# A change to a kernel

A Trainium2 kernel in raw Bass. Each change is traced through the code before it is run; then its result is given, and at the end why.

## The inputs

From the reference program:

~~~python
D_MODEL = 1024
BATCH = 1
SEQ = 256
DEPTH = 2
D_MIX = D_MODEL
GROUP_W = D_MIX // 4
HEAD_DIM = 64
GLA_HEADS = GROUP_W // HEAD_DIM
GLA_GATE_RANK = 16
GLA_GATE_NORMALIZER = 16.0
GLA_CHUNK = 64
FOX_HEADS = GROUP_W // HEAD_DIM
FOX_BLOCK = 128
SSM_HEADS = GROUP_W // HEAD_DIM
SSM_HEAD_DIM = HEAD_DIM
SSM_GROUPS = 2
SSM_STATE = 128
SSM_CONV = 4
SSM_CHUNK = 128
SSM_XBC = GROUP_W + 2 * SSM_GROUPS * SSM_STATE
SC_GROUPS = 4
SC_CONV = 3
D_FF = 2816
EPS = 1e-6
GLA_COLS = 4 * GROUP_W + GLA_GATE_RANK
FOX_COLS = 3 * GROUP_W + FOX_HEADS
SSM_COLS = GROUP_W + SSM_XBC + SSM_HEADS
SC_COLS = 3 * GROUP_W
IN_COLS = GLA_COLS + FOX_COLS + SSM_COLS + SC_COLS
N_MEM = 256
ATT_GROUPS = ((128, 1), (512, 4), (2048, 16))
N_ATT_GROUPS = len(ATT_GROUPS)
ATT_HEADS = 4
ATT_HEAD_DIM = 128
ATT_WIDTH = ATT_HEADS * ATT_HEAD_DIM
Q_BLOCK = 128
HGRN_EXPAND = 128
HGRN_WIDTH = D_MODEL
HGRN_HEADS = HGRN_WIDTH // HGRN_EXPAND
HGRN_CHUNK = 64
X_HEADS = 4
ROPE_THETA = 10000.0
def setup_inputs(seed=0):
    out = dict(first_inputs(seed))
    for name, value in second_inputs(seed + 1).items():
        if name != "x":
            out[name + "_2"] = value
    return out
def setup_inputs(seed=0):
    import zlib
    import numpy as np
    out = dict(_drawn_inputs(seed))
    spreads = {}
    factors = {'ffn1_norm': 2.892,
     'gla_b_gate': 3.411,
     'gla_norm': 7.067,
     'fox_q_norm': 5.343,
     'fox_k_norm': 6.597,
     'fox_out_norm': 4.093,
     'ssm_conv_b': 2.873,
     'ssm_norm': 4.406,
     'sc_out_norm': 4.464,
     'ffn2_norm': 5.26,
     'ffn1_norm_2': 7.552,
     'mix_norm_2': 4.664,
     'hgrn_lower_bounds_2': 3.732,
     'hgrn_head_norm_2': 8.0,
     'xattn_norm_2': 8.0,
     'mem_norm_2': 8.0,
     'ffn2_norm_2': 8.0,
     'final_norm_2': 2.833}
    for name, (base, spread) in spreads.items():
        noise = np.random.default_rng([zlib.crc32(name.encode()), seed]).standard_normal(out[name].shape)
        drawn = base * np.exp(spread * noise) if base else spread * noise
        out[name] = jnp.asarray(drawn.astype(out[name].dtype))
    for name, factor in factors.items():
        out[name] = (out[name] * factor).astype(out[name].dtype)
    return out
~~~

## The kernel

This version passes the check below. Parts that the changes do not touch are left out, as marked.

~~~python
from contextlib import ExitStack
import numpy as np
import concourse.bass as bass
from concourse import mybir
P = 128
T = 256
TT = T // P
D = 1024
KD = D // P
DFF = 2816
NF = DFF // T
DEPTH = 2
EPS = 1e-6
NEG = -1e30
RING = 6
CW = 256
# ... lines 17 to 31 left out
PROJ2 = ([("f", H_F + CW * c, "F", c) for c in range(4)] + [("q", H_Q + CW * c, "F", c) for c in range(4)]
         + [("i", H_I + CW * c, "T", c) for c in range(4)] + [("og", H_O + CW * c, "F", c) for c in range(4)]
         + [p for g in range(4) for p in
            [(("aq", "ak")[r // 6], AW * (r // 6) + CW * (r % 6), "F", r % 6) for r in range(3 * g, 3 * g + 3)]
            + [("av", 2 * AW + CW * g, "T", g)]]
         + [("av", 2 * AW + CW * c, "T", c) for c in (4, 5)])
GATES = [("gb", G_B + CW * c, "F", c) for c in range(4)] + [("ga", G_A + CW * c, "F", c) for c in range(4)]
# ... lines 39 to 42 left out
ROWS1 = [("ffn1_norm", 8), ("mix_norm", 8), ("ffn2_norm", 8), ("gla_b_gate", 2), ("gla_norm", 2),
         ("fox_out_norm", 2), ("ssm_conv_b", 6), ("ssm_norm", 2), ("sc_out_norm", 2),
         ("ssm_conv_w", 24), ("sc_conv_w", 6), ("fox_q_norm", 1), ("fox_k_norm", 1)]
ROWS2 = [("ffn1_norm_2", 8), ("mix_norm_2", 8), ("hgrn_head_norm_2", 8), ("xattn_norm_2", 8),
         ("mem_norm_2", 8), ("ffn2_norm_2", 8)]
def row_starts(rows):
    at, out = 0, {}
    for name, n in rows:
# ... lines 51 to 53 left out
COL1, NROW1 = row_starts(ROWS1)
COL2, NROW2 = row_starts(ROWS2)
LEVELS = [1, 2, 4, 8, 16, 32, 64, 128]
class Step:
    def __init__(self, eng, sem):
        self.eng, self.sem, self.n = eng, sem, 0
# ... lines 60 to 62 left out
    def wait(self):
        if self.n:
            self.eng.wait_ge(self.sem, self.n)
# ... lines 66 to 68 left out
def build(nc, A, out):
    with ExitStack() as ctx:
        def sb(name, shape, dt=F32):
            return ctx.enter_context(nc.sbuf_tensor(name, shape, dt))
        sems = {}
        scope = [ExitStack()]
        def S(name):
            if name not in sems:
                sems[name] = scope[0].enter_context(nc.semaphore(name))
            return sems[name]
        def clear_signals():
            with nc.Block() as block:
                @block.gpsimd
                def _(pool):
# ... lines 83 to 88 left out
        PS = ctx.enter_context(nc.psum_tensor("PS", [P, 8, 512], F32))
        xT = sb("xT", [P, KD, T])
        hT = sb("hT", [P, KD, T])
        ring = sb("ring", [P, RING, KD * CW])
# ... lines 93 to 101 left out
        cols1 = sb("cols1", [P, DEPTH, NROW1])
        cols2 = sb("cols2", [P, DEPTH, NROW2])
# ... lines 104 to 112 left out
        def carve():
            at = [0]
            def take(*shape, at_=None):
                n = int(np.prod(shape))
                a0 = at[0] if at_ is None else at_
                assert a0 + n <= ARENA, (a0, n)
                ap = arena[:, a0:a0 + n]
                if at_ is None:
                    at[0] += n
                if len(shape) == 1:
                    return ap
                names = "abcd"[:len(shape)]
                return ap.rearrange(f"p ({' '.join(names)}) -> p {' '.join(names)}",
                                    **{c: s for c, s in zip(names, shape)})
            take.at = at
            return take
        def bank(b, n=512):
            return PS[:, b, 0:n]
        def bank2(b):
# ... lines 132 to 137 stand in the diff
            dst = ring[:, n % RING, 0:k * w].rearrange("p (k w) -> p k w", k=k)
            sp.dma_start(dst, src).then_inc(S(f"landed{n % RING}"), 16)
        def chunk(n, k, w):
            return ring[:, n % RING, 0:k * w].rearrange("p (k w) -> p k w", k=k)
        def wait_chunk(pe, n, i=0):
            pe.wait_ge(S(f"landed{n % RING}"), 16 * (n // RING + 1) + i * 16)
        def norm_act(act, p, src, ready=None):
            for j in range(4):
                if ready:
                    act.wait_ge(ready, j + 1)
                act.activation(sq[:, 2 * j:2 * j + 2, :], src[:, 2 * j:2 * j + 2, :], ACT.Square)\
                   .then_inc(S(p + "squares"), 1)
            act.wait_ge(S(p + "sums"), 1)
            act.activation(rstd[:], bank(4, T), ACT.Sqrt, scale=1.0 / D, bias=epst[:, 0:1])\
# ... lines 152 to 168 left out
            dve.wait_ge(S(p + "rstd"), 1)
        def scaled_dve(dve, p, dst, src, gain, with_rstd, ready=None):
            for k in range(KD):
                if ready and k % 2 == 0:
                    dve.wait_ge(ready, k // 2 + 1)
                if with_rstd:
                    dve.scalar_tensor_tensor(dst[:, k, :], src[:, k, :], pcol[:, gain + k:gain + k + 1], rstd[:],
                                             ALU.mult, ALU.mult).then_inc(S(p + "in_ready"), 1)
                else:
                    dve.tensor_scalar(dst[:, k, :], src[:, k, :], pcol[:, gain + k:gain + k + 1], None,
                                      ALU.mult).then_inc(S(p + "in_ready"), 1)
        def ffn_sp(sp, c0, wg, wu, wd):
            def cols(w, s):
# ... lines 182 to 189 stand in the diff
                    n = c0 + 2 + 3 * j
                    load_chunk(sp, n, cols(wg, s), (KD, CW), i)
# ... lines 192 to 198 stand in the diff
                for f in range(2):
                    for k in range(KD):
                        if first and f == 0:
                            pe.wait_ge(S(p + "in_ready"), k + 1)
                        m = pe.matmul(bank2(b)[:, f, :], w[:, k, f * P:(f + 1) * P], hT[:, k, :],
                                      start=(k == 0), stop=(k == KD - 1))
                m.then_inc(S("chunk_done"), 1)
            def down(n, b, i, hs, last):
                w = chunk(n, 2, D)
                wait_chunk(pe, n, i)
                pe.wait_ge(S(p + "hidden"), hs)
                for k in range(2):
                    for o in range(KD):
                        m = pe.matmul(bank2(4 + o // 2)[:, o % 2, :], w[:, k, o * P:(o + 1) * P],
                                      h_ff[:, b, k * T:(k + 1) * T],
# ... lines 214 to 221 stand in the diff
                for j in range(2):
                    n = c0 + 2 + 3 * j
                    up(n, 1 - j, i)
                    up(n + 1, 3 - j, i)
                    down(n + 2, j, i, 2 * i + (1 + j), False)
            down(c0 + 3 * NF - 1, 0, 0, NF, True)
        def zero_sums_pe(pe, p):
            pe.wait_ge(S(p + "root"), 1)
            for b in range(4, 8):
                pe.matmul(bank(b, 2), zeros[:], zeros[:, 0:2], start=True, stop=False, skip_group_check=True)
        def ffn_act(act, p, c0):
            def silu(b, n_gs):
                act.wait_ge(S(p + "gate_scaled"), n_gs)
                act.activation(s_sb[:, b, :], g_sc[:, b, :], ACT.Silu).then_inc(S(p + "silu"), 1)
            silu(0, 1)
            with act.Fori(0, (NF - 1) // 2) as i:
                for j in range(2):
                    silu(1 - j, 2 * i + (2 + j))
        def ffn_dve(dve, p, c0):
            def step(b, s, n_done, n_prev_down):
                dve.wait_ge(S("chunk_done"), n_done)
                dve.tensor_tensor(g_sc[:, b, :].rearrange("p (a n) -> p a n", a=2), bank2(b), over(rstd[:], 2),
                                  ALU.mult).then_inc(S(p + "gate_scaled"), 1)
                dve.wait_ge(S("chunk_done"), n_done + 1)
# ... lines 246 to 249 left out
                if n_prev_down is not None:
                    dve.wait_ge(S("chunk_done"), n_prev_down)
                dve.tensor_tensor(h_ff[:, b, :], s_sb[:, b, :], u_sc[:, b, :], ALU.mult)\
                   .then_inc(S(p + "hidden"), 1)
            step(0, 0, RING + c0 + 1, None)
            with dve.Fori(0, (NF - 1) // 2) as i:
                for j in range(2):
                    n = c0 + 2 + 3 * j
                    step(1 - j, 2 * i + (1 + j), i * RING + (RING + n + 1), i * RING + (RING + n))
            dve.wait_ge(S("chunk_done"), RING + c0 + 3 * NF)
# ... lines 260 to 263 left out
        def gemm_sp(sp, c0, srcs, k=KD):
            for n, src in enumerate(srcs):
                load_chunk(sp, c0 + n, src, (k, CW))
        def gemm_pe(pe, c0, layouts, rhs, k_=KD):
            for n, lay in enumerate(layouts):
                w = chunk(c0 + n, k_, CW)
                b = n
                wait_chunk(pe, c0 + n)
# ... lines 272 to 279 left out
                m.then_inc(S("chunk_done"), 1)
        def gemm_pe1(pe, n, b, rhs, lay="F", kn=KD):
            w = chunk(n, kn, CW)
# ... lines 283 to 288 left out
            m.then_inc(S("chunk_done"), 1)
        def residual_dve(dve, p, c0):
            for n in range(4):
                dve.wait_ge(S("chunk_done"), RING + c0 + n + 1)
                x2 = xT[:, 2 * n:2 * n + 2, :]
                dve.tensor_tensor(x2, bank2(n), x2, ALU.add).then_inc(S(p + "x_ready"), 1)
        def colchunks(w, offs, kt=KD):
            return [w[:, o:o + CW].rearrange("(k p) f -> p k f", p=P) for o in offs]
# ... lines 297 to 326 left out
        def soft_dve(dve, st, sf, between):
            U = len(sf.units)
            p = sf.p
            for u in range(U + 2):
                if u < U:
# ... lines 332 to 335 left out
                    if mask is None:
# ... lines 337 to 350 left out
        def soft_act(act, sf, evacs, between):
            U = len(sf.units)
            p = sf.p
            for u in range(U + 2):
                if u < U:
                    n, mask = sf.units[u]["n"], sf.units[u]["mask"]
                    act.wait_ge(S(p + "max"), u + 1)
                    src = sf.area(u, n) if mask is None else soft_w[:, u % 2, 0:n]
                    act.activation(soft_w[:, u % 2, 0:n], src, ACT.Exp, scale=sf.scale, bias=soft_m[:, u % 2, 1:2],
                                   accum_out=soft_m[:, u % 2, 2:3]).then_inc(S(p + "exp"), 1)
                between(u)
                if 1 <= u <= U:
                    v = u - 1
                    n = sf.units[v]["n"]
                    act.wait_ge(S(p + "turn"), v + 1)
                    if v >= 2:
                        act.wait_ge(S(p + "pv"), v - 1)
                    act.activation(soft_t[:, v % 2, 0:n], sf.area(v, n), ACT.Copy).then_inc(S(p + "turned"), 1)
                if u >= 2 and (u - 2) in evacs:
# ... lines 370 to 377 stand in the diff
        def ffn_dve_all(dve, p, c0, gain, ready):
            scaled_dve(dve, p, hT, xT, gain, False, ready)
            norm_dve(dve, p)
            ffn_dve(dve, p, c0)
        def halves(ap, m):
            v = ap.rearrange("p a t -> p (a t)").rearrange("p (b h m) -> p b h m", h=2, m=m)
            return v[:, :, 0, :], v[:, :, 1, :]
        def last_of(first, m):
            return first[:, :, m - 1:m].broadcast_to([P, first.shape[1], m])
        def apply_scores(pe, b, h, v, a):
            po, ct = 64 * (h % 2), h // 2
            o = bank2(b)[po:po + 64, ct, :]
            pe.matmul(o, v[:, 0, 64 * h:64 * h + 64], a[:, 0:T], start=True, stop=False, skip_group_check=True)
            return pe.matmul(o[:, P:T], v[:, 1, 64 * h:64 * h + 64], a[:, T:T + P], start=False, stop=True,
                             skip_group_check=True)
        def head_norm(dve, st, root, src, ors, gain, tile, gate):
            dve.wait_ge(S(root), 1)
            st.then(dve.reciprocal(ors, ors))
            for c in range(2):
                m = dve.scalar_tensor_tensor(mix[:, tile + c, :], src[:, c, :], pcol[:, gain + c:gain + c + 1],
                                             ors[:, c, :], ALU.mult, ALU.mult)
                if gate is not None:
                    st.then(m)
                    m = dve.tensor_tensor(mix[:, tile + c, :], mix[:, tile + c, :], gate[:, c, :], ALU.mult)
            m.then_inc(S("mix_done"), 1)
# ... lines 403 to 428 stand in the diff
                for m, v in ((ident, 0.0), (ones64, 0.0), (upper, 1.0), (neg_causal, 0.0), (ones, 1.0),
                             (zeros, 0.0), (epst, EPS)):
                    st.then(pool.memset(m[:], v))
                for c in range(2):
                    st.then(pool.memset(ones64[64 * c:64 * c + 64, 64 * c:64 * c + 64], 1.0))
                for c in (0, 2):
                    u = upper[:, c * P:(c + 1) * P]
                    st.then(pool.affine_select(out=u, in_=u, compare_op=ALU.is_ge, fill=0.0, base=0,
                                               pattern=[[1, P]], channel_multiplier=-1))
                u = neg_causal[:, P:2 * P]
                st.then(pool.affine_select(out=u, in_=u, compare_op=ALU.is_ge, fill=NEG, base=0, pattern=[[-1, P]],
                                           channel_multiplier=1))
                pool.affine_select(out=ident[:], in_=ident[:], compare_op=ALU.not_equal, fill=1.0, base=0,
                                   pattern=[[-1, P]], channel_multiplier=1).then_inc(S("masks"), 1)
            @block.tensor
            def _(pe):
# ... lines 445 to 451 left out
                pe.wait_ge(S("rows"), 16 * 2 * (len(ROWS1) + 2 + len(ROWS2)))
                for l in range(DEPTH):
                    pe.transpose(PS[:, 4, l * NROW1:(l + 1) * NROW1], rows_in[0:NROW1, l, :], ident[0:NROW1, 0:NROW1])
                    m = pe.transpose(PS[:, 5, l * NROW2:(l + 1) * NROW2], rows_in[0:NROW2, 2 + l, :],
# ... lines 456 to 458 left out
            def _(dve):
# ... lines 460 to 468 left out
        gq, gk, gg, fq, fk, sz, db, dc, dv = (take(2, T) for _ in range(9))
        gv, fv = take(2, T), take(2, T)
        PAD = 4
        xp, Bp, Cp, cp = (take(2, PAD + T) for _ in range(4))
        xs, Bc, Cc, cc = (take(2, T) for _ in range(4))
# ... lines 474 to 492 left out
        (s_o, s_q, s_r), (g_o, g_q, g_r), (c_q, c_r), (f_o, f_q, f_r) = (
            [take(2, T) for _ in range(n)] for n in (3, 3, 2, 3))
        Fq, Fk = take(2, T), take(2, T)
        with nc.Fori(0, DEPTH) as layer:
            W = {n: A[n][layer] for n in ("ffn1_w_gate", "ffn1_w_up", "ffn1_w_down", "ffn2_w_gate", "ffn2_w_up",
                                          "ffn2_w_down", "w_in", "w_out", "gla_w_gate_up")}
            c_ffn1, c_proj = 0, 3 * NF
            c_out = c_proj + len(PROJ1)
            c_ffn2 = c_out + 4
# ... lines 502 to 514 left out
                        return m
                    def pv(pe, w, h=h, t=t, po=po, ct=ct):
                        o = bank2(3)[po:po + 64, ct, t * P:(t + 1) * P]
                        for j in range(t + 1):
                            m = pe.matmul(o, fv[:, j, 64 * h:64 * h + 64], w[:, j * P:(j + 1) * P],
                                          start=(j == 0), stop=(j == t), skip_group_check=True)
                        return m
                    fox_units.append({"n": P * (t + 1), "mask": neg_causal[:, P * (1 - t):2 * P],
                                      "score": score, "pv": pv})
            fox = Soft("fox_", fox_units, 1.0)
            with nc.Block() as block:
                @block.sync
                def _(sp):
                    ffn_sp(sp, c_ffn1, W["ffn1_w_gate"], W["ffn1_w_up"], W["ffn1_w_down"])
# ... lines 529 to 534 stand in the diff
                    for a in (xp, Bp, Cp, cp):
                        pool.memset(a[:, :, 0:PAD], 0.0).then_inc(S("pool_zero"), 1)
# ... lines 537 to 543 stand in the diff
                        pe.wait_ge(S("mix_in_ready"), k + 1)
                        m = pe.matmul(PS[0:16, 5, 0:T], wsm[:, k, 0:16], hT[:, k, :], start=(k == 0),
                                      stop=(k == KD - 1))
                    m.then_inc(S("lr_psum"), 1)
                    for t in range(2):
                        for k in range(KD):
                            m = pe.matmul(PS[:, 6, 8 * t:8 * t + 8], hT[:, k, t * P:(t + 1) * P], wsm[:, k, 16:24],
                                          start=(k == 0), stop=(k == KD - 1))
                    m.then_inc(S("tok_psum"), 1)
                    def proj(n0, n1):
                        for n in range(n0, n1):
                            if n >= 2:
                                pe.wait_ge(S("proj_out"), n - 1)
                            gemm_pe1(pe, c_proj + n, n % 2, hT, PROJ1[n][2])
# ... lines 558 to 651 left out
                    soft_pe(pe, fox, {}, between)
                    pe.wait_ge(S("fox_sq"), 1)
                    pe.matmul(bank(4), ones64[:], f_q, start=True, stop=True).then_inc(S("fox_sum"), 1)
                    for last in range(2):
                        pe.wait_ge(S("mix_done"), (3, 4)[last])
                        for n in range(4):
                            if not last:
                                wait_chunk(pe, c_out + n)
                            w = chunk(c_out + n, KD, CW)
                            for f in range(2):
                                for k in ((0, 1, 4, 5, 6, 7), (2, 3))[last]:
                                    if n == 3 and f == 0 and k == 0:
                                        pe.wait_ge(S("fox_o_out"), 1)
                                    m = pe.matmul(bank2(n)[:, f, :], w[:, k, f * P:(f + 1) * P], mix[:, k, :],
# ... lines 666 to 672 stand in the diff
                    for o, n, at in ((A_LR, 16, 0), (B_F, 4, 16), (C_DT, 4, 20)):
                        act.dma_start(wsm[:, :, at:at + n], W["w_in"][:, o:o + n]
                                       .rearrange("(k p) f -> p k f", p=P)).then_inc(S("small"), 16)
                    act.dma_start(wgu[0:16, :], W["gla_w_gate_up"]).then_inc(S("small"), 16)
                    for t in range(2):
                        for name, at in (("fox_b_forget", 0), ("ssm_dt_bias", 4)):
                            act.dma_start(tb[:, t, at:at + 4], A[name][layer].partition_broadcast(P))\
                                .then_inc(S("small"), 16)
                    act.dma_start(tD, A["ssm_D"][layer].partition_broadcast(P)).then_inc(S("small"), 16)
                    act.dma_start(tA, A["ssm_A_log"][layer].partition_broadcast(P)).then_inc(S("small"), 16)
                    ffn_act_all(act, "ffn1_", c_ffn1, None)
                    norm_act(act, "mix_", xT, S("ffn1_x_ready"))
                    pads = {"xs": xp, "B": Bp, "C": Cp}
                    dst = {"a_q": gq, "a_k": gk, "a_v": gv, "b_q": fq, "b_k": fk, "b_v": fv, "d_c": dc, "d_v": dv,
                           "d_b": db, "a_g": gg, "c_z": sz}
                    def out_of_bank(n0, n1):
                        for n in range(n0, n1):
                            name = PROJ1[n][0]
                            act.wait_ge(S("chunk_done"), RING + c_proj + n + 1)
# ... lines 692 to 719 left out
                    for c in range(2):
                        g = act.activation(zg[:, c, :], bank2(7)[:, c, :], ACT.Identity,
                                           bias=pcol[:, COL1["gla_b_gate"] + c:COL1["gla_b_gate"] + c + 1])
# ... lines 723 to 733 left out
                    for c in range(6):
                        act.wait_ge(S("conv_acc"), c + 1)
                        a = (xs, Bc, Cc)[c // 2][:, c % 2, :]
                        act.activation(a, a, ACT.Silu, bias=pcol[:, COL1["ssm_conv_b"] + c:COL1["ssm_conv_b"] + c + 1])\
# ... lines 738 to 783 left out
                    ffn_act_all(act, "ffn2_", c_ffn2, S("mixo_x_ready"))
                @block.vector
                def _(dve):
                    st = Step(dve, S("dve_step"))
                    dve.tensor_copy(pcol[:, 0:NROW1].unsqueeze(1), cols1[:, bass.ds(layer, 1), :])\
                       .then_inc(S("cols"), 1)
                    dve.wait_ge(S("cols"), 1)
                    ffn_dve_all(dve, "ffn1_", c_ffn1, COL1["ffn1_norm"], None)
                    norm_dve(dve, "mix_")
                    scaled_dve(dve, "mix_", hT, xT, COL1["mix_norm"], True)
# ... lines 794 to 817 left out
                    for m in (1, 2, 4, 8, 16, 32):
                        first, second = halves(za, m)
                        st.then(dve.tensor_tensor(second, second, last_of(first, m), ALU.add))
                    first, second = halves(za, 64)
                    k64 = K64.rearrange("p a b n -> p (a b) n")
                    dve.tensor_tensor(k64, last_of(first, 64), first, ALU.subtract).then_inc(S("gla_pref"), 1)
                    def conv(c):
                        src = (xp, Bp, Cp)[c // 2][:, c % 2, :]
                        dst = (xs, Bc, Cc)[c // 2][:, c % 2, :]
                        dve.wait_ge(S("proj_out"), 2 + c // 2)
                        w0 = COL1["ssm_conv_w"] + c
                        st.then(dve.tensor_scalar(dst, src[:, PAD:PAD + T], pcol[:, w0 + 18:w0 + 19], None, ALU.mult))
                        for j in range(3):
                            m = dve.scalar_tensor_tensor(dst, src[:, PAD - 3 + j:PAD - 3 + j + T],
# ... lines 832 to 838 left out
                    st.then(dve.tensor_tensor(second, second, last_of(first, 64), ALU.add))
# ... lines 840 to 893 left out
                    for c, (a, r, g) in enumerate(((fq, Fq, "fox_q_norm"), (fk, Fk, "fox_k_norm"))):
                        st.then(dve.reciprocal(r, r))
                        m = dve.scalar_tensor_tensor(a, a, pcol[:, COL1[g]:COL1[g] + 1], r, ALU.mult, ALU.mult)
# ... lines 897 to 908 left out
                    head_norm(dve, st, "ssd_root", s_o, s_r, COL1["ssm_norm"], 4, None)
                    def between(u):
                        if u == 1:
                            head_norm(dve, st, "gla_root", g_o, g_r, COL1["gla_norm"], 0, gg)
                        if u == 2:
# ... lines 914 to 916 left out
                            for c in range(2):
                                w0 = COL1["sc_conv_w"] + c
# ... lines 919 to 925 left out
                        if u == 6:
                            head_norm(dve, st, "sc_root", db, c_r, COL1["sc_out_norm"], 6, None)
                    soft_dve(dve, st, fox, between)
                    head_norm(dve, st, "fox_root", f_o, f_r, COL1["fox_out_norm"], 2, None)
                    residual_dve(dve, "mixo_", c_out)
                    ffn_dve_all(dve, "ffn2_", c_ffn2, COL1["ffn2_norm"], S("mixo_x_ready"))
# ... lines 932 to 957 left out
        memn, kx, qx, ox = (take(KD, T) for _ in range(4))
        vx = take(2, D)
        with nc.Block() as block:
            min_ = hT[:].rearrange("p k t -> p (k t)").rearrange("p (a n) -> p a n", a=TT)
            posi = work[:, 0:T].bitcast(I32)
            ang, nf, rr = work[:, T:2 * T], work[:, 2 * T:3 * T], work[:, 3 * T:4 * T]
            ni = work[:, 4 * T:5 * T].bitcast(I32)
            iot = work[:, 5 * T:6 * T].bitcast(I32)
            low = work[:, 6 * T:7 * T].bitcast(I32)
            invf = work[:, 7 * T:7 * T + 1]
            lbm = work[:, 8 * T:8 * T + 8]
            @block.sync
            def _(sp):
                sp.dma_start(min_, A["mem_2"][0].rearrange("(a p) n -> p a n", p=P)).then_inc(S("mem_in"), 16)
                sp.dma_start(posi, A["positions_2"][0].partition_broadcast(P)).then_inc(S("rope_in"), 16)
                sp.dma_start(invf, A["inv_freq"].rearrange("(p a) -> p a", a=1)).then_inc(S("rope_in"), 16)
# ... lines 974 to 979 stand in the diff
                pool.iota(iot, pattern=[[-1, T]], base=384, channel_multiplier=1).then_inc(S("iota"), 1)
                st.then(pool.memset(lmask, 0.0))
                for c in range(2):
                    q = slice(64 * c, 64 * c + 64)
                    st.then(pool.affine_select(out=lmask[q, 0, :], in_=lmask[q, 0, :], compare_op=ALU.not_equal,
                                               fill=1.0, base=0, pattern=[[-1, 64]], channel_multiplier=1))
                    for l in range(6):
                        m = 1 << l
                        v = lmask[q, l + 1, :].rearrange("p (b h m) -> p b h m", h=2, m=m)[:, :, 1, :]
                        st.then(pool.memset(v, 1.0))
                        st.then(pool.affine_select(out=v, in_=v, compare_op=ALU.is_ge, fill=0.0, base=0,
                                                   pattern=[[-2 * m, 32 // m], [0, m]], channel_multiplier=1))
                        st.then(pool.affine_select(out=v, in_=v, compare_op=ALU.is_ge, fill=0.0, base=m - 1,
# ... lines 993 to 1003 left out
            def _(pe):
# ... lines 1005 to 1010 left out
                pe.wait_ge(S("rows"), 32)
# ... lines 1012 to 1014 left out
            def _(act):
# ... lines 1016 to 1022 left out
            def _(dve):
# ... lines 1024 to 1061 left out
        with nc.Fori(0, DEPTH) as layer:
            W = {n: A[n + "_2"][layer] for n in ("ffn1_w_gu", "ffn1_w_down", "ffn2_w_gu", "ffn2_w_down", "w_in",
                                                 "w_att_branch", "w_hgrn_branch", "w_mix_out", "xattn_wq",
                                                 "xattn_wkv", "xattn_wo")}
            c_ffn1, c_proj = 0, 3 * NF
# ... lines 1067 to 1072 left out
            c_ffn2 = c_xo + 4
            idx = {(name, c): n for n, (name, _, _, c) in enumerate(PROJ2)}
            evens = [CW * c for c in range(4)]
# ... lines 1076 to 1113 left out
                        return m
                    x_units.append({"n": T, "mask": None, "score": score, "pv": pv})
            xatt = Soft("xat_", x_units, 1.0 / 16.0)
            with nc.Block() as block:
                @block.sync
                def _(sp):
                    def ffn(c0, p):
                        ffn_sp(sp, c0, W[p + "_w_gu"][:, 0:DFF], W[p + "_w_gu"][:, DFF:2 * DFF], W[p + "_w_down"])
                    ffn(c_ffn1, "ffn1")
                    gemm_sp(sp, c_proj, colchunks(W["w_in"], [o for _, o, _, _ in PROJ2 + GATES]))
                    gemm_sp(sp, c_hg, colchunks(W["w_hgrn_branch"], evens))
                    gemm_sp(sp, c_att, colchunks(W["w_att_branch"], evens), 4)
                    gemm_sp(sp, c_mix, colchunks(W["w_mix_out"], evens))
                    gemm_sp(sp, c_cross, [colchunks(W["xattn_wq"] if m == "q" else W["xattn_wkv"],
# ... lines 1128 to 1133 stand in the diff
                def proj_pe(pe, n0, n1):
                    for n in range(n0, n1):
                        w = chunk(c_proj + n, KD, CW)
                        wait_chunk(pe, c_proj + n)
                        if n >= 2:
                            pe.wait_ge(S("proj_out"), n - 1)
                        for f in range(2):
                            for k in range(KD):
                                if n == 0 and f == 0:
                                    pe.wait_ge(S("mix_in_ready"), k + 1)
                                a, b = ((w[:, k, f * P:(f + 1) * P], hT[:, k, :]) if PROJ2[n][2] == "F" else
                                        (hT[:, k, f * P:(f + 1) * P], w[:, k, :]))
                                m = pe.matmul(bank2(n % 2)[:, f, :], a, b, start=(k == 0), stop=(k == KD - 1))
                        m.then_inc(S("chunk_done"), 1)
# ... lines 1148 to 1154 stand in the diff
                        h, t, hl, b = u // 2, u % 2, u // 2 % 2, 4 + u % 2
                        if u >= 2:
                            pe.wait_ge(S("hg_masked"), u - 1)
                        for c in range(2):
                            o = t * P + 64 * c
                            for l in range(7):
                                ks, qs = ((hk[:, h, o:o + 64], hq[:, h, o:o + 64]) if l == 0 else
                                          (X[:, l - 1, hl, o:o + 64], X[:, l - 1, hl, o:o + 64]))
                                pe.matmul(PS[64 * c:64 * c + 64, b, 64 * l:64 * l + 64], ks, qs, start=True,
                                          stop=True, skip_group_check=True)
                        o = t * P
                        m = pe.matmul(PS[0:64, b, 448:512], X[:, 6, hl, o:o + 64], X[:, 6, hl, o + 64:o + P],
                                      start=True, stop=True, skip_group_check=True)
                        if t == 1:
# ... lines 1169 to 1231 left out
                        else:
                            pe.wait_ge(S("cross_out"), n - 1)
                        gemm_pe1(pe, c_cross + n, n % 2, hT if m == "q" else memn, "T" if m == "v" else "F")
                    def cross_fill(u):
                        if u in CROSS_FILL:
                            cross_pe(CROSS_FILL[u])
                    pe.wait_ge(S("mem_in_ready"), 8)
                    cross_pe(0)
                    norm_pe(pe, "xa_")
                    for n in range(1, CROSS_AHEAD):
                        if CROSS[n] == ("q", 0):
                            pe.wait_ge(S("xa_in_ready"), 8)
                        cross_pe(n)
# ... lines 1245 to 1251 stand in the diff
                        src = bank2(n % 2)
                        act.wait_ge(S("chunk_done"), RING + c_proj + n + 1)
                        if name in ("aq", "ak"):
                            r = c + (6 if name == "ak" else 0)
                            if r >= 2:
                                act.wait_ge(S("rope"), r - 1)
                            act.activation(rp[:, r % 2, 0], src, ACT.Copy)
                            act.activation(rp[0:64, r % 2, 1], src[64:128], ACT.Copy, scale=-1.0)
                            m = act.activation(rp[64:128, r % 2, 1], src[0:64], ACT.Copy)
                        elif name in ("i", "av"):
                            m = act.activation({"i": hv, "av": av}[name][:, :, CW * c:CW * (c + 1)], src, ACT.Copy)
                        else:
                            dst, f, s = {"f": (hP, ACT.Sigmoid, 1.0), "q": (hq, ACT.Copy, float(P) ** -0.5),
                                         "og": (hog, ACT.Silu, 1.0)}[name]
                            m = act.activation(dst[:, 2 * c:2 * c + 2, :], src, f, scale=s)
                        m.then_inc(S("proj_out"), 1)
                @block.scalar
                def _(act):
                    st = Step(act, S("act_step"))
                    ffn_act_all(act, "ffn1_", c_ffn1, None)
# ... lines 1272 to 1311 left out
                    def gates(u):
                        if 1 <= u < 9:
                            n = u - 1
                            act.wait_ge(S("chunk_done"), RING + c_gate + n + 1)
# ... lines 1316 to 1318 left out
                    def cross_act(n):
                        m, c = CROSS[n]
                        act.wait_ge(S("chunk_done"), RING + c_cross + n + 1)
                        dst = vx[:, :, CW * c:CW * (c + 1)] if m == "v" else (kx, qx)[m == "q"][:, 2 * c:2 * c + 2, :]
# ... lines 1323 to 1331 left out
                    ffn_act_all(act, "ffn2_", c_ffn2, S("xo_x_ready"))
# ... lines 1333 to 1341 left out
                def _(dve):
                    st = Step(dve, S("dve_step"))
                    dve.tensor_copy(pcol[:, 0:NROW2].unsqueeze(1), cols2[:, bass.ds(layer, 1), :])\
                       .then_inc(S("cols"), 1)
                    dve.wait_ge(S("cols"), 1)
                    st.then(dve.tensor_copy(lbc[:, 0:1, :], lb01[:, bass.ds(layer, 1), :]))
                    st.then(dve.tensor_scalar(lbc[:, 1, :], lbc[:, 0, :], -1.0, 1.0, ALU.mult, ALU.add))
                    ffn_dve_all(dve, "ffn1_", c_ffn1, COL2["ffn1_norm_2"], None)
                    norm_dve(dve, "mix_")
                    scaled_dve(dve, "mix_", hT, xT, COL2["mix_norm_2"], True)
# ... lines 1352 to 1362 left out
                    def before(g):
# ... lines 1364 to 1366 left out
                        for l, m in enumerate(LEVELS):
                            first, second = halves(pr, m)
                            xf, xs_ = halves(X[:, l], m)
                            dve.tensor_tensor(xf, last_of(first, m), first, ALU.subtract)
                            dve.tensor_copy(xs_, second).then_inc(S("pre"), 1)
                            dve.wait_ge(S("pre"), 8 * g + l + 1)
                            if m < P:
                                st.then(dve.tensor_tensor(second, second, last_of(first, m), ALU.add))
                    def decayed(g):
                        for l, m in enumerate(LEVELS):
# ... lines 1377 to 1408 left out
                    def hg_output(u):
# ... lines 1410 to 1412 left out
                        elif u == 1:
                            for k in range(KD):
                                gc = COL2["hgrn_head_norm_2"] + k
# ... lines 1416 to 1418 left out
                        elif u == 2:
# ... lines 1420 to 1422 left out
                    for k in range(KD):
                        gc = COL2["mem_norm_2"] + k
# ... lines 1425 to 1427 left out
                    for n in range(8):
                        dve.wait_ge(S("chunk_done"), RING + c_hg + n + 1)
# ... lines 1430 to 1435 left out
                            dve.wait_ge(S("branch_out"), n)
                            st.then(dve.tensor_tensor(brt, bank2(n % 2), sgA[:, 2 * c:2 * c + 2, :], ALU.mult))
                            dve.tensor_tensor(m2, m2, brt, ALU.add).then_inc(S("branch_out"), 1)
                    residual_dve(dve, "mixo_", c_mix)
                    norm_dve(dve, "xa_")
                    scaled_dve(dve, "xa_", hT, xT, COL2["xattn_norm_2"], True)
                    soft_dve(dve, st, xatt, lambda u: None)
                    residual_dve(dve, "xo_", c_xo)
                    ffn_dve_all(dve, "ffn2_", c_ffn2, COL2["ffn2_norm_2"], S("xo_x_ready"))
            clear_signals()
        end_part()
        with nc.Block() as block:
            rows = sq[:].rearrange("p k t -> p (k t)").rearrange("p (a n) -> p a n", a=TT)
# ... lines 1449 to 1454 stand in the diff
            @block.scalar
            def _(act):
                norm_act(act, "fin_", xT)
            @block.tensor
            def _(pe):
                pe.wait_ge(S("rows"), 16)
                pe.transpose(bank(0, 8), prow[0:8, :], ident[0:8, 0:8]).then_inc(S("cols_turn"), 1)
                norm_pe(pe, "fin_")
                for a in range(TT):
                    for k in range(KD):
                        if a == 0:
                            pe.wait_ge(S("fin_in_ready"), k + 1)
                        m = pe.transpose(PS[:, 2 * a + k // 4, (k % 4) * P:(k % 4 + 1) * P],
# ... lines 1468 to 1471 left out
            def _(dve):
                dve.wait_ge(S("cols_turn"), 1)
                dve.tensor_copy(pcol[:, 0:8], bank(0, 8)).then_inc(S("cols"), 1)
                dve.wait_ge(S("cols"), 1)
                norm_dve(dve, "fin_")
                scaled_dve(dve, "fin_", hT, xT, 0, True)
                for j in range(4):
                    dve.wait_ge(S("row_turn"), j + 1)
                    dve.tensor_copy(rows[:, j // 2, 512 * (j % 2):512 * (j % 2) + 512], bank(j))\
                       .then_inc(S("rows_out"), 1)
        end_part()
_INS = ['x', 'ffn1_norm', 'ffn1_w_gate', 'ffn1_w_up', 'ffn1_w_down', 'mix_norm', 'w_in', 'gla_w_gate_up',
        'gla_b_gate', 'gla_norm', 'fox_b_forget', 'fox_q_norm', 'fox_k_norm', 'fox_out_norm', 'ssm_conv_w',
        'ssm_conv_b', 'ssm_dt_bias', 'ssm_A_log', 'ssm_D', 'ssm_norm', 'sc_conv_w', 'sc_out_norm', 'w_out',
        'ffn2_norm', 'ffn2_w_gate', 'ffn2_w_up', 'ffn2_w_down', 'mem_2', 'positions_2', 'ffn1_norm_2',
        'ffn1_w_gu_2', 'ffn1_w_down_2', 'mix_norm_2', 'w_in_2', 'hgrn_lower_bounds_2', 'hgrn_head_norm_2',
# ... lines 1488 to 1509 left out
~~~

## The check

Each version is built for the chip and then run in the instruction-level simulator with its race detector on. The run must end, and the outputs must be finite and agree with the reference within bounds. A version can fail by a data race, a semaphore race, a deadlock, NaN or inf, wrong values, a read of memory that it has not written, or a refusal by the build. The simulator fills memory that was never written with NaN and refuses most reads of bytes that still belong to an earlier tile.

## Change 1, to the kernel above

~~~diff
--- before.py
+++ after.py
@@ -132,6 +132,18 @@
             return PS[:, b, :].rearrange("p (a n) -> p a n", a=2)
         def over(ap, k):
             return ap.unsqueeze(1).broadcast_to([P, k, ap.shape[-1]])
+        ahead = {stack: [ctx.enter_context(nc.semaphore(f"ahead{stack}_{j}")) for j in range(2)]
+                 for stack in (1, 2)}
+        def first_chunks(stack, layer):
+            wg, wu = ((A["ffn1_w_gate"][layer], A["ffn1_w_up"][layer]) if stack == 1 else
+                      (A["ffn1_w_gu_2"][layer][:, 0:DFF], A["ffn1_w_gu_2"][layer][:, DFF:2 * DFF]))
+            return [w[:, 0:CW].rearrange("(k p) f -> p k f", p=P) for w in (wg, wu)]
+        def load_ahead(sp, stack, layer, n_chunks=None):
+            for j, src in enumerate(first_chunks(stack, layer)):
+                if n_chunks is not None:
+                    last_user = (n_chunks - 1 - j) // RING * RING + j
+                    sp.wait_ge(S("chunk_done"), RING + last_user + 1)
+                sp.dma_start(chunk(j, KD, CW), src).then_inc(ahead[stack][j], 16)
         def load_chunk(sp, n, src, dst_shape, i=0):
             sp.wait_ge(S("chunk_done"), n + 1 + i * RING)
             k, w = dst_shape
@@ -182,8 +194,9 @@
                 return w[:, bass.ts(s, CW)].rearrange("(k p) f -> p k f", p=P)
             def rows(s):
                 return wd[bass.ts(s, T), :].rearrange("(k p) f -> p k f", p=P)
-            load_chunk(sp, c0, cols(wg, 0), (KD, CW))
-            load_chunk(sp, c0 + 1, cols(wu, 0), (KD, CW))
+            if c0:
+                load_chunk(sp, c0, cols(wg, 0), (KD, CW))
+                load_chunk(sp, c0 + 1, cols(wu, 0), (KD, CW))
             with sp.Fori(0, (NF - 1) // 2) as i:
                 for j in range(2):
                     s = 2 * i + (1 + j)
@@ -192,7 +205,7 @@
                     load_chunk(sp, n + 1, cols(wu, s), (KD, CW), i)
                     load_chunk(sp, n + 2, rows(s - 1), (2, D), i)
             load_chunk(sp, c0 + 3 * NF - 1, rows(NF - 1), (2, D))
-        def ffn_pe(pe, p, c0):
+        def ffn_pe(pe, p, c0, stack, layer):
             def up(n, b, i=0, first=False):
                 w = chunk(n, KD, CW)
                 wait_chunk(pe, n, i)
@@ -214,8 +227,11 @@
                                       start=False, stop=(last and k == 1),
                                       skip_group_check=True)
                 m.then_inc(S("chunk_done"), 1)
-            up(c0, 0, first=True)
-            up(c0 + 1, 2)
+            for j in range(2):
+                if c0 == 0:
+                    pe.wait_ge(ahead[stack][j], 16 * layer + 16)
+                    pe.sem_inc(S(f"landed{j}"), 16)
+                up(c0 + j, 2 * j, first=(j == 0))
             norm_pe(pe, p)
             zero_sums_pe(pe, p)
             with pe.Fori(0, (NF - 1) // 2) as i:
@@ -370,8 +386,6 @@
                     act.wait_ge(S(p + "pv"), u - 1)
                     dst, src = evacs[u - 2]
                     act.activation(dst, src, ACT.Copy).then_inc(S(p + "o_out"), 1)
-        def ffn_pe_all(pe, p, c0):
-            ffn_pe(pe, p, c0)
         def ffn_act_all(act, p, c0, ready):
             norm_act(act, p, xT, ready)
             ffn_act(act, p, c0)
@@ -403,26 +417,29 @@
         with nc.Block() as block:
             xin = hT[:].rearrange("p k t -> p (k t)").rearrange("p (a n) -> p a n", a=TT)
             rows_in = sq[:, 0:2, :].rearrange("p a t -> p (a t)").rearrange("p (l n) -> p l n", l=4)
+            def rows_dma(eng, l):
+                for name, n in ROWS1:
+                    r = rows_in[COL1[name]:COL1[name] + n, l, :]
+                    src = A[name][l]
+                    if name in ("fox_q_norm", "fox_k_norm"):
+                        for c in range(2):
+                            eng.dma_start(r[:, 64 * c:64 * c + 64], src.rearrange("(a n) -> a n", a=1))\
+                               .then_inc(S("rows"), 16)
+                    elif name.endswith("conv_w"):
+                        eng.dma_start(r, src.rearrange("j (k p) -> (j k) p", p=P)).then_inc(S("rows"), 16)
+                    else:
+                        eng.dma_start(r, src.rearrange("(k p) -> k p", p=P)).then_inc(S("rows"), 16)
+                for name, n in ROWS2:
+                    eng.dma_start(rows_in[COL2[name]:COL2[name] + n, 2 + l, :],
+                                  A[name][l].rearrange("(k p) -> k p", p=P)).then_inc(S("rows"), 16)
             @block.sync
             def _(sp):
                 sp.dma_start(xin, A["x"][0].rearrange("(a p) n -> p a n", p=P)).then_inc(S("x_in"), 16)
+                rows_dma(sp, 1)
+                load_ahead(sp, 1, 0)
             @block.scalar
             def _(act):
-                for l in range(DEPTH):
-                    for name, n in ROWS1:
-                        r = rows_in[COL1[name]:COL1[name] + n, l, :]
-                        src = A[name][l]
-                        if name in ("fox_q_norm", "fox_k_norm"):
-                            for c in range(2):
-                                act.dma_start(r[:, 64 * c:64 * c + 64], src.rearrange("(a n) -> a n", a=1))\
-                                   .then_inc(S("rows"), 16)
-                        elif name.endswith("conv_w"):
-                            act.dma_start(r, src.rearrange("j (k p) -> (j k) p", p=P)).then_inc(S("rows"), 16)
-                        else:
-                            act.dma_start(r, src.rearrange("(k p) -> k p", p=P)).then_inc(S("rows"), 16)
-                    for name, n in ROWS2:
-                        act.dma_start(rows_in[COL2[name]:COL2[name] + n, 2 + l, :],
-                                      A[name][l].rearrange("(k p) -> k p", p=P)).then_inc(S("rows"), 16)
+                rows_dma(act, 0)
             @block.gpsimd
             def _(pool):
                 st = Step(pool, S("pool_step"))
@@ -529,6 +546,7 @@
                     gemm_sp(sp, c_proj, colchunks(W["w_in"], [o for _, o, _ in PROJ1]))
                     gemm_sp(sp, c_out, colchunks(W["w_out"], [CW * c for c in range(4)]))
                     ffn_sp(sp, c_ffn2, W["ffn2_w_gate"], W["ffn2_w_up"], W["ffn2_w_down"])
+                    load_ahead(sp, 1, 1 - layer, c_ffn2 + 3 * NF)
                 @block.gpsimd
                 def _(pool):
                     pool.memset(at_, 0.0).then_inc(S("pool_zero"), 1)
@@ -537,7 +555,7 @@
                 @block.tensor
                 def _(pe):
                     pe.sem_inc(S("chunk_done"), RING)
-                    ffn_pe_all(pe, "ffn1_", c_ffn1)
+                    ffn_pe(pe, "ffn1_", c_ffn1, 1, layer)
                     norm_pe(pe, "mix_")
                     pe.wait_ge(S("small"), 16 * 10)
                     for k in range(KD):
@@ -666,7 +684,7 @@
                                                   start=(f == 0 and k == 0), stop=(k == 3), skip_group_check=True)
                             if last:
                                 m.then_inc(S("chunk_done"), 1)
-                    ffn_pe_all(pe, "ffn2_", c_ffn2)
+                    ffn_pe(pe, "ffn2_", c_ffn2, 1, layer)
                 @block.scalar
                 def _(act):
                     st = Step(act, S("act_step"))
@@ -974,6 +992,7 @@
                 for l in range(DEPTH):
                     sp.dma_start(prow[8 * l:8 * l + 8, :], A["hgrn_lower_bounds_2"][l]
                                  .rearrange("(k p) -> k p", p=P)).then_inc(S("rows"), 16)
+                load_ahead(sp, 2, 0)
             @block.gpsimd
             def _(pool):
                 st = Step(pool, S("pool_step"))
@@ -1128,6 +1147,7 @@
                                                     [CW * c + (D if m == "v" else 0)])[0] for m, c in CROSS])
                     gemm_sp(sp, c_xo, colchunks(W["xattn_wo"], evens))
                     ffn(c_ffn2, "ffn2")
+                    load_ahead(sp, 2, 1 - layer, c_ffn2 + 3 * NF)
                 @block.gpsimd
                 def _(pool):
                     pool.memset(hat[64:P, :, 0:64], 0.0).then_inc(S("pool_zero"), 1)
@@ -1148,7 +1168,7 @@
                 @block.tensor
                 def _(pe):
                     pe.sem_inc(S("chunk_done"), RING)
-                    ffn_pe_all(pe, "ffn1_", c_ffn1)
+                    ffn_pe(pe, "ffn1_", c_ffn1, 2, layer)
                     norm_pe(pe, "mix_")
                     proj_pe(pe, 0, 16)
                     def hg_maps(u):
@@ -1245,7 +1265,7 @@
                     soft_pe(pe, xatt, {4: 1, 6: 2}, cross_fill)
                     pe.wait_ge(S("xat_o_out"), 4)
                     gemm_pe(pe, c_xo, "FFFF", ox)
-                    ffn_pe_all(pe, "ffn2_", c_ffn2)
+                    ffn_pe(pe, "ffn2_", c_ffn2, 2, layer)
                 def proj_act(act, n0, n1):
                     for n in range(n0, n1):
                         name, _, _, c = PROJ2[n]
@@ -1449,6 +1469,9 @@
             @block.sync
             def _(sp):
                 sp.dma_start(prow[0:8, :], A["final_norm_2"].rearrange("(k p) -> k p", p=P)).then_inc(S("rows"), 16)
+                for j in range(2):
+                    sp.wait_ge(ahead[1][j], 16 * (DEPTH + 1))
+                    sp.wait_ge(ahead[2][j], 16 * (DEPTH + 1))
                 sp.wait_ge(S("rows_out"), 4)
                 sp.dma_start(out[0].rearrange("(a p) n -> p a n", p=P), rows).then_inc(S("stored"), 16)
                 sp.wait_ge(S("stored"), 16)
~~~

### Trace

1. The diff, in order.
 - Helpers: four semaphores `ahead{1,2}_{0,1}` held in `ctx`. `first_chunks` gives the source views, and `load_ahead` writes ring slots 0 and 1.
 - `ffn_sp`: chunks c0 and c0+1 are loaded only if `c0` is nonzero.
 - `ffn_pe`: for c0 == 0, a wait on `ahead[stack][j]`, then `sem_inc` of `landed{j}` by 16. Banks are 0 and 2 as before.
 - `ffn_pe_all` is removed, and its four callers now pass stack and layer.
 - First block: row DMAs are split, SP taking l=1 and Activation l=0, followed by `load_ahead(sp, 1, 0)`.
 - Ends of the SP streams in both stacks: `load_ahead(sp, stack, 1 - layer, c_ffn2 + 3 * NF)`.
 - Second setup block: `load_ahead(sp, 2, 0)`.
 - Last block: SP waits for 48 on all four ahead semaphores.

2. Row loads. For each l, ROWS1 has 13 names with two doubled, which makes 15 DMAs, and ROWS2 adds 6, so 21. Over both queues that is 42 × 16 = 672. The wait is `16 * 2 * (len(ROWS1) + 2 + len(ROWS2))` = 16 × 2 × 21 = 672. It needs every increment, so which queue finishes first does not matter. Destinations are `rows_in` planes l and 2+l, hence 0 and 2 on Activation, 1 and 3 on SP. They are disjoint.

3. Chunk shape. `chunk(j, KD, CW)` is [128, 8, 256]. The source `w[:, 0:CW]` rearranged is also [128, 8, 256]. For stack 2 the gate is columns 0:256 of the first DFF half and the up matrix those of the second half. This is what `cols(wg, 0)` and `cols(wu, 0)` gave. The bytes match.

4. Do the skipped loads upset chunk counts? NF = 11, so an FFN has 33 chunks. SP now starts at chunk 2, which waits `chunk_done` >= 3, met by the initial PE increment of RING = 6. Chunk 6 goes to slot 0 and waits for 7, which comes after PE's matmuls on chunk 0. Chunk 7 waits for 8. The numbering is intact, and ffn2 with nonzero c0 still loads all 33.

5. Can the manual increment of `landed0` mix with a DMA increment? PE waits for `ahead[.][0]`, adds 16, then `wait_chunk` needs 16 * (0 // 6 + 1) = 16. The next DMA on slot 0 is chunk 6, issued only after chunk 0's completion has made `chunk_done` 7. Its 16 makes 32, which chunk 6 waits for. Slot 1 is likewise ordered through chunk 1 and count 8. No wait can be met by the wrong increments.

6. Ahead counts within stack 1. The first block brings each to 16. Layer 0 waits 16 * 0 + 16 = 16. Its end loads layer 1 - 0 = 1, to 32. Layer 1 waits for 32 and gets the right weights. Its end loads layer 0 again, to 48, although no layer follows in that stack. Stack 2 has the same sequence: 16, 32, 48. The final threshold 16 * (DEPTH + 1) = 48 is reachable for all four. Each new increment follows PE's wait for the preceding one through `chunk_done`, so the counts themselves are ordered. Their names do not enter the `sems` dictionary. The body of `clear_signals` is not printed, so what it clears is left to that unseen code.

7. Is the slot free when the tail load overwrites it? With N = c_ffn2 + 33, `last_user = (N - 1 - j) // 6 * 6 + j` is the largest chunk below N whose residue is j. For an example N of 100, j=0 gives 96 and j=1 gives 97. The waits are 103 and 104, and the final `chunk_done` is 106. Both are reachable. Since `up` and `down` each increment only on their last matmul, and matmuls complete in program order, all reads of the slot are over. The wait stands in the same layer before clearing, so the overwrite of consumed weights closes.

8. Does each destination write have an order with the next write of that slot? Within a stack, the layer 1 wait on ahead = 32 receives the preload before chunk 6 can overwrite slot 0. The first block's load is received by layer 0's wait for 16. Those are closed.

9. The same question is asked at the stack boundary. After stack 1's layer 1, SP issues DMAs for slots 0 and 1 that raise `ahead[1][0]` and `ahead[1][1]` from 32 to 48. No layer of stack 1 waits for 48. In the next setup block SP issues the memory, position, frequency and lower-bound loads, then `load_ahead(sp, 2, 0)`. `n_chunks` is None there, so the `chunk_done` wait is skipped and a DMA goes into exactly `chunk(0, KD, CW)` and `chunk(1, KD, CW)`. The first printed wait on `ahead[1][j]` for 48 is in the last block of the kernel.

10. Could the common SP queue close this? The Trainium skill's DMA bandwidth and descriptors page says that two DMAs on the same engine and queue are pipelined. When a later descriptor completes, an earlier one has finished reading but not necessarily writing, and the ordering an author has is the completion semaphore. The second pair uses `ahead[2]`, whose increments are different. The page does say that each semaphore increment is a strongly ordered write, after every earlier write of that SDMA engine, so `ahead[2]` reaching 16 may in hardware imply the older data has landed. It does not order the two data writes among themselves: the older gate weights of stack 1 may land over stack 2's.

11. Could the block boundary close it? An engine meeting a barrier after `dma_start` has issued the transfer, while completion is reported by its semaphore. Lines 932 to 957 are left out, so a wait there cannot be excluded, but none is printed and the changed hunks add none. In elapsed time the redundant 1 MiB transfers would probably finish during the FFN tail and the clearing, which would leave values right; an ordering detector does not use that slack.

12. Does the reader share the hazard? Stack 2 layer 0's PE waits for `ahead[2][j]` >= 16, then reads slot j. The old DMA writes that slot and signals only `ahead[1][j]`. So its write is also unordered by semaphore with this matmul read. At the kernel's end the stack 2 spare load has no later ring reader, and SP waits for 48, so that end closes.

13. Weighing. Counts, shapes, recycling and the cross-layer handoff hold. The exposed place is the spare stack 1 preload against the stack 2 initial preload in ring slots 0 and 1, present on every run as an unordered pair. A deadlock or wrong count is not indicated. The forecast is a data race at that boundary, tempered by the unseen boundary lines and by the possibility that the detector treats one queue as ordered.

Verdict before the run: it fails with a data race (chance of passing: 42 in 100).

### Result

The version failed with a data race.

~~~text
RaceCondition: Single-core race (core 0)
WRITE(ring) without proper synchronization with prior op WRITE(ring) that updates ahead1_0 to 48, but this WRITE only waited on ahead1_0 >= 32. Both are SDMA packets (numbered per (queue, engine) ring, over the whole run, in the order their producers registered them): prior is packets on HWDGE queue of SP (qSPDynamicHW) engines 0,1,2,3,4,5,6,7,8,9,10,11,12,13,14,15 (#190 on engine 0); current is packets on HWDGE queue of SP (qSPDynamicHW) engines 0,1,2,3,4,5,6,7,8,9,10,11,12,13,14,15 (#197 on engine 0): same ring (engine 0), but no packet from #190 up to (not including) #197 carries DMB or WB, [cut]
Prior Instruction I-491 :  SP DMACopy out=[dt.float32@ring_set:[[12288, 128], [256, 8], [1, 256]], R64[SP_bcreg0_lo:SP_bcreg0_hi]] in=[dt.float32@in_ffn1_w_gate_dram_set:R[SP_tmp_489][[2816, 128], [360448, 8], [1, 256]], R64[SP_bcreg0_lo:SP_bcreg0_hi]] queue=qSPDynamicHW mode=Copy oob_is_err=True cce_op=AluOpType.bypass single_packet=False ant_dge_precooked=True  update:S[ahead1_0]+=16
Current Instruction I-2311 :  SP DMACopy out=[dt.float32@ring_set:[[12288, 128], [256, 8], [1, 256]]] in=[dt.float32@in_ffn1_w_gu_2_dram_set:[[5632, 128], [720896, 8], [1, 256]]] queue=qSPDynamicHW mode=Copy oob_is_err=True cce_op=AluOpType.bypass single_packet=False ant_dge_precooked=True  update:S[ahead2_0]+=16
~~~

## Trying a fix

Step 9 found this fault. Prior `I-491` is the spare stack 1 gate preload, raising `ahead1_0` to 48; current `I-2311` is `load_ahead(sp, 2, 0)`, ordered only after 32. SP must receive both 48s before overwriting slots 0 and 1; slot 1 has the same gap.

~~~diff
--- before.py
+++ after.py
@@ -993,4 +993,6 @@
                     sp.dma_start(prow[8 * l:8 * l + 8, :], A["hgrn_lower_bounds_2"][l]
                                  .rearrange("(k p) -> k p", p=P)).then_inc(S("rows"), 16)
+                for j in range(2):
+                    sp.wait_ge(ahead[1][j], 16 * (DEPTH + 1))
                 load_ahead(sp, 2, 0)
             @block.gpsimd
~~~

Both spare writes are received before either stack 2 preload is issued, and PE's later reads follow through `ahead[2]`. The counts 16, 32 and 48 are reached before this block, so no deadlock arises provided the unprinted clearing leaves these semaphores alone, as the reported 48 suggests. The spare stack 2 load is received in the last block. The remaining risk is a fault in stack 2 that the stopped run never reached. Chance of passing: 88 in 100.

The patched version passed the check.

The pass confirms that with both waits no race is reported; the patched version was not run on a chip. The patch cures the fault, giving up only the overlap of stack 1's spare loads with stack 2's first loads. One phrase is too strong: "The counts 16, 32 and 48 are reached before this block". The spare loads are issued before it, but 48 may arrive inside it. The last block's `ahead[1]` wait is now redundant. Skipping the spare load in stack 1's last layer would also remove this pair of writes, but the last block's `ahead[1]` waits would then have to be lowered to 32, since 48 would never be reached; that form was not run.

## Why change 1 failed

The rule that decides the case is in the Trainium skill's page on DMA bandwidth and descriptors: writes of two DMAs on one queue are not ordered, and the wait for the first one's full completion count is what orders them.

Before the change, PE received each load of these slots through `wait_chunk`, and `load_chunk` waited on `chunk_done` before the next write. The spare load has no PE reader, so that chain did not cover it.

On a chip the rule leaves the order of the writes open, so stale stack 1 weights could survive. The intervening work makes that unlikely; not run.

The trace in hindsight. The forecast was right. Steps 9 and 10 decided it and hold. Step 11 rested on the left-out lines between the stacks, and step 6 left the body of `clear_signals` unread. The message settles the first doubt, since no ordering wait lay between the two writes, and also that the detector does not take two such writes on one SP queue as ordered. Step 12 goes too far where it calls PE's read unordered with the old write. By the strongly ordered increment that step 10 names, and with both DMAs on the same 16 engines as the message shows, `ahead[2]` reaching 16 means that the old data has landed too. The message reports only the two writes; what the open order can leave for PE is the wrong bytes.

To carry over. When a prefetch is issued at the end of every loop trip, check who waits for the last trip's spare load before its buffer is written again, even by the same DMA queue.
